# A change to a kernel

A Trainium2 kernel in Tile. Each change is traced through the code before it is run; then its result is given, and at the end why.

## The inputs

From the reference program:

~~~python
D_MODEL = 1024
BATCH = 1
SEQ = 1024
DEPTH = 1
PLE_DIM = 256
GRID_W = 64
H_DIFF = 4
DH_DIFF = 64
DV_DIFF = 2 * DH_DIFF
H_NA = 8
DH_NA = 64
WIN_R = 8
WIN_C = 16
N_BUCKETS = 32
MAX_DIST = 128
Q_BLOCK = 128
W_A = H_DIFF * DV_DIFF
W_B = H_NA * DH_NA
D_MIX = W_A + W_B
SPLITS = (
    2 * H_DIFF * DH_DIFF,
    2 * H_DIFF * DH_DIFF,
    W_A,
    W_A,
    W_B,
    W_B,
    W_B,
    W_B,
)
D_IN = sum(SPLITS)
EPS = 1e-6
NEG = -1e30
kernel_name = "hybrid_diffattn_natten_encoder_layer"
_first_inputs = setup_inputs
_narrow_inputs = setup_inputs
~~~

The reference program's inputs, by name, type and shape:

~~~text
x: float32 [1, 1024, 1024]
p: float32 [1, 1, 1024, 256]
norm_g: float32 [1, 1024]
w_in: float32 [1, 1024, 4096]
w_out: float32 [1, 1024, 1024]
q_norm_a: float32 [1, 64]
k_norm_a: float32 [1, 64]
lam_q1: float32 [1, 64]
lam_k1: float32 [1, 64]
lam_q2: float32 [1, 64]
lam_k2: float32 [1, 64]
subln_g: float32 [1, 128]
t5_bias: float32 [32, 4]
q_norm_b: float32 [1, 64]
k_norm_b: float32 [1, 64]
na_rpb: float32 [1, 8, 15, 31]
w_ple_gate: float32 [1, 1024, 1024]
w_ple_proj: float32 [1, 256, 1024]
~~~

## The kernel

This version passes the check below. Parts that the changes do not touch are left out, as marked.

~~~python
from contextlib import ExitStack
import concourse.bass as bass
import concourse.tile as tile
from concourse import mybir
from concourse._compat import with_exitstack
F32 = mybir.dt.float32
F32R = mybir.dt.float32r
I32 = mybir.dt.int32
AF = mybir.ActivationFunctionType
OP = mybir.AluOpType
DRAM = bass.MemoryType.DRAM
PSUM = bass.MemoryType.PSUM
P = 128
D = 1024
S = 1024
D_IN = 4096
EPS = 1e-6
LAM_INIT = 0.8 - 0.6 * 1.0
BIG = 3.0e38
NB2 = 11
COL = dict(qa=0, ka=512, va=1024, za=1536, qb=2048, kb=2560, vb=3072, zb=3584)
COL0 = (0, 8, 24, 40)
WID = (24, 32, 32, 24)
OSC = 2.0 ** -40
FMAX_SC = 2.0 ** 48 * (1.0 - 2.0 ** -24)
def ap_of(t, off, dims):
    return bass.AP(tensor=t.tensor, offset=t.offset + off, ap=[list(d) for d in dims])
def back(t, off, dims):
    return bass.AP(tensor=t.tensor, offset=t.offset + off, ap=[list(t.ap[0])] + [list(d) for d in dims])
@with_exitstack
def layer_kernel(ctx, tc, x, p, ngr, w_in, w_out, gains, lamv, t5p, rpbp, w_gate, w_ple,
                 onehot, pen, sel, out):
    nc = tc.nc
    sb = ctx.enter_context(tc.tile_pool(name="sb", bufs=1))
    psp = ctx.enter_context(tc.tile_pool(name="psp", bufs=1, space=PSUM))
    dr = ctx.enter_context(tc.tile_pool(name="dr", bufs=1, space=DRAM))
    ctx.enter_context(tc.manual_schedule())
    cnt = [0]
    def nm(s):
        cnt[0] += 1
        return f"{s}_{cnt[0]}"
    def T8(shape, dt=F32, n="t8"):
        return sb.tile(shape, dt, name=nm(n), tag="b8", bufs=16)
    def T4(shape, dt=F32, n="t4"):
        return sb.tile(shape, dt, name=nm(n), tag="b4", bufs=8)
    def TA(shape, dt=F32, n="ta"):
        return sb.tile(shape, dt, name=nm(n), tag="a4", bufs=6)
    def T2(shape, dt=F32, n="t2"):
        return sb.tile(shape, dt, name=nm(n), tag="b2", bufs=NB2)
    def T15(shape, dt=F32, n="t15"):
        return sb.tile(shape, dt, name=nm(n), tag="b2", bufs=NB2)
    def TS(shape, dt=F32, n="ts"):
        return sb.tile(shape, dt, name=nm(n), tag="sm", bufs=16)
    def T16(shape, dt=F32, n="t16"):
        return sb.tile(shape, dt, name=nm(n), tag="s16", bufs=5)
    def TN(shape, dt=F32, n="tn"):
        return sb.tile(shape, dt, name=nm(n), tag="nz", bufs=10)
    def CT(shape, dt=F32, n="c"):
        n = nm(n)
        return sb.tile(shape, dt, name=n, tag=n, bufs=1)
    def PS(shape, n="ps"):
        return psp.tile(shape, F32, name=nm(n), tag="ps", bufs=4)
    def PS2(shape, n="ps2"):
        return psp.tile(shape, F32, name=nm(n), tag="ps2", bufs=2)
    def DT(shape, dt=F32, n="d"):
        n = nm(n)
        return dr.tile(shape, dt, name=n, tag=n, bufs=1)
    def raw(a):
        return a.bitcast(F32) if a.dtype == F32R else a
    def ld(o, i):
        return nc.sync.dma_start(raw(o), raw(i))
    def st(o, i):
        return nc.sync.dma_start(raw(o), raw(i))
    def stp(o, i):
        return nc.gpsimd.dma_start(raw(o), raw(i))
# ... lines 76 to 78 left out
    V = nc.vector
    G = nc.gpsimd
    pt_ = T8([P, 8, 256], n="p")
    wpr = T8([P, 2, D], n="wpr")
    wpv = w_ple.rearrange("(k q) d -> q k d", q=P)
    xts = {}
    def load_p(i):
        ld(pt_[:, 2 * i:2 * i + 2], p[i * 256:i * 256 + 256, :].rearrange("(t q) d -> q t d", q=P))
    def load_x(i):
        xt = T8([P, 2, D], n="x")
        for u in range(2):
            t = 2 * i + u
            ld(xt[:, u], x[t * P:(t + 1) * P, :])
            xts[t] = xt[:, u]
    load_p(0)
    for c in range(2):
        for k in range(2):
            ld(wpr[:, k, c * 512:c * 512 + 512], wpv[:, k, c * 512:c * 512 + 512])
    load_x(0)
    ngb = T4([P, D], n="ngb")
    ld(ngb, ap_of(ngr, 0, [[0, P], [1, D]]))
    gv = CT([P, 5], n="gv")
    ld(gv, gains)
    jp = T15([P, P], I32, "jp")
    G.iota(jp, pattern=[[1, P]], base=0, channel_multiplier=-1)
    idn = CT([P, P], n="idn")
    V.tensor_scalar(idn, jp, 0.0, None, op0=OP.is_equal)
    nhalf = CT([P, 16], n="nhalf")
    V.memset(nhalf, -0.5)
    ones = CT([P, 1], n="ones")
    V.memset(ones, 1.0)
    PAIRS = (("kb", "vb"), ("qb", "ka"), ("va", "qa"))
    SEQ = [(pi, n) for pi in range(3) for n in ("P1", "P2")]
    SEQ += [(pi, n) for pi in range(3) for n in ("P5", "P6", "P7", "P4", "P3")]
    LEFT = dict(P1="A11", P2="A12", P6="S2", P5="S1", P3="S4", P7="S3", P4="A22")
    RIGHT = dict(P1=((0, 0),), P2=((1, 0),), P5=((0, 1), (0, 0)), P6=((1, 1),), P7=((0, 0),), P4=((1, 0),),
                 P3=((1, 1),))
    chunks = [(pi, n, k) for pi, n in SEQ for k in range(4)]
    steps = [(pi, n, h) for pi, n in SEQ for h in range(2)]
    raws = {}
    wts = {}
    tk = {}
    def w_load(j):
        if j >= len(chunks):
            return
        pi, n, k = chunks[j]
        raws[j] = []
        for rh, ch in RIGHT[n]:
            r = T2([P, 512], n="wraw")
            c, r0 = COL[PAIRS[pi][ch]], rh * 512 + k * P
            ld(r, w_in[r0:r0 + P, c:c + 512])
            raws[j].append(r)
    def w_sum(j):
        if j >= len(chunks):
            return
        pi, n, k = chunks[j]
        r = raws[j][0]
        if n == "P5":
            G.tensor_tensor(r, r, raws[j][1], op=OP.subtract)
            tk[1, k] = r
        elif n == "P6":
            G.tensor_tensor(r, r, tk.pop((1, k)), op=OP.subtract)
            tk[2, k] = r
        elif n == "P7":
            G.tensor_tensor(r, tk[2, k], r, op=OP.subtract)
        elif n == "P4":
            G.tensor_tensor(r, r, tk.pop((2, k)), op=OP.subtract)
        raws[j] = r
    def w_split(j):
        if j >= len(chunks):
            return
        r = raws.pop(j)
        w = T4([P, 2, 512], F32R, n="w")
        wts[chunks[j]] = w
        act(w[:, 0], r, AF.Copy)
        V.tensor_tensor(w[:, 1], r, w.bitcast(F32)[:, 0], op=OP.subtract)
    psb = {}
    def step_mm(i, k0, k1):
        pi, pr_, h = steps[i]
        new = pr_ not in ("P2", "P4")
        if new and k0 == 0:
            psb[h] = PS2([P, 2, 512], "ips")
        cont = not new
        lh, ll = XA[LEFT[pr_]]
        for k in range(k0, k1):
            w = wts[pi, pr_, k]
            for u in range(2):
                a = (2 * h + u) * P
                ps = psb[h][:, u]
                mm(ps, lh[:, k, a:a + P], w[:, 0], start=(new and k == 0), stop=False, skip_group_check=cont)
                mm(ps, lh[:, k, a:a + P], w[:, 1], start=False, stop=False, skip_group_check=cont)
                mm(ps, ll[:, k, a:a + P], w[:, 0], start=False, stop=(k == 3), skip_group_check=cont)
    U = {}
    ud = [None] + [DT([P, 4, 512], n="ud") for _ in range(2)]
    def u_reload(pi):
        U[0] = T8([P, 4, 512], n="U0")
        ld(U[0], ud[pi])
    def step_evac(i):
        pi, n, h = steps[i]
        ps = psb[h]
        hs = slice(2 * h, 2 * h + 2)
        if n == "P1" and pi == 0:
            if h == 0:
                U[0] = T8([P, 4, 512], n="U0")
            act(U[0][:, hs], ps, AF.Copy)
            return None
        if n == "P5":
            if h == 0:
                U[1] = T8([P, 4, 512], n="U1")
            act(U[1][:, hs], ps, AF.Copy)
            return None
        if n == "P6":
            V.tensor_tensor(U[0][:, hs], ps, U[0][:, hs], op=OP.add)
            G.tensor_tensor(U[1][:, hs], U[1][:, hs], U[0][:, hs], op=OP.add)
            return None
        c = TA([P, 2, 512], n="C")
        if n == "P1":
            act(c, ps, AF.Copy)
            pst.append(lambda: st(ud[pi][:, hs], c))
            return None
        if n == "P2":
            act(c, ps, AF.Copy)
        else:
            V.tensor_tensor(c, ps, U[n != "P4"][:, hs], op=OP.add)
        return PAIRS[pi][n in ("P7", "P3")], (0 if n in ("P2", "P3") else 4) + 2 * h, c
    wph = T8([P, 2, D], F32R, n="wph")
    wpl = T8([P, 2, D], F32R, n="wpl")
    def split_ple(c):
        cs = slice(c * 512, c * 512 + 512)
        for k in range(2):
            act(wph[:, k, cs], wpr[:, k, cs], AF.Copy)
            (G if c else V).tensor_tensor(wpl[:, k, cs], wpr[:, k, cs], wph.bitcast(F32)[:, k, cs], op=OP.subtract)
    def warm(n):
        ps = PS([P, P], "warm")
        for i in range(n):
            mm(ps, idn, idn, start=True, stop=True)
    ppd = [DT([P, D], n="ppd") for _ in range(8)]
    phl = {}
    po = {}
    pst = []
    def ple_t(t):
        tp = PS([P, 2, P], "tp")
        for k in range(2):
            nc.tensor.transpose(tp[:, k], pt_[:, t, k * P:(k + 1) * P], idn)
        h = T15([P, 2, P], F32R, "ph")
        l = T15([P, 2, P], F32R, "pl")
        act(h, tp, AF.Copy)
        V.tensor_tensor(l, tp, h.bitcast(F32), op=OP.subtract)
        phl[t] = (h, l)
    def ple_mm(t, c0=0, c1=2):
        h, l = phl[t]
        if c0 == 0:
            po[t] = TA([P, D], n="pp")
        o = po[t]
        for c in range(c0, c1):
            cs = slice(c * 512, c * 512 + 512)
            ps = PS([P, 512], "pps")
            for i, (a, w) in enumerate(((h, wph), (l, wph), (h, wpl))):
                for k in range(2):
                    mm(ps, a[:, k], w[:, k, cs], start=(i + k == 0), stop=(i + k == 3))
            if c == 0:
                act(o[:, cs], ps, AF.Copy, scale=0.5)
            else:
                V.tensor_scalar(o[:, cs], ps, 0.5, None, op0=OP.mult)
        if c1 == 2:
            pst.append(lambda: st(ppd[t], o))
    def ple_st():
        while pst:
            pst.pop(0)()
    XA = {}
    a21d = DT([P, 2, 4, 512], F32R, n="a21")
    def x_tiles(*names):
        for n in names:
            XA[n] = (T8([P, 4, 512], F32R, n="xh"), T8([P, 4, 512], F32R, n="xl"))
    def xq(kc, hf):
        return XA["A%d%d" % (hf + 1, kc // 4 + 1)]
    def xh(kc, a, b):
        return xq(kc, a // 512)[0][:, kc % 4, a % 512:a % 512 + b - a]
    def xl(kc, a, b):
        return xq(kc, a // 512)[1][:, kc % 4, a % 512:a % 512 + b - a]
    xhats = {}
    def x_norm(t):
        xt = xts.pop(t)
        ss = TS([P, 1], n="xss")
        hat = TA([P, D], n="xhat")
        act(hat, xt, AF.Square, accum_out=ss)
        ms = TS([P, 1], n="xms")
        V.tensor_scalar(ms, ss, 1.0 / D, EPS, op0=OP.mult, op1=OP.add)
        rs = TS([P, 1], n="xrs")
        G.tensor_tensor(rs, ms, nhalf[:, 0:1], op=OP.pow)
        V.scalar_tensor_tensor(hat, xt, rs, ngb, op0=OP.mult, op1=OP.mult)
        xhats[t] = hat
    def split(n, ts, src, low):
        h, l = XA[n]
        act(h[:, :, ts], src, AF.Copy)
        low.tensor_tensor(l[:, :, ts], src, h.bitcast(F32)[:, :, ts], op=OP.subtract)
    def x_trans(t):
        hat = xhats.pop(t)
        u = t % 4
        ts = slice(u * P, u * P + P)
        pt = [PS([P, 4, P], "xtp") for _ in range(2)]
        for b in range(2):
            for k in range(4):
                kc = 4 * b + k
                nc.tensor.transpose(pt[b][:, k], hat[:, kc * P:(kc + 1) * P], idn)
        if t < 4:
            split("A11", ts, pt[0], V)
            split("A12", ts, pt[1], V)
            return
        a21 = T2([P, 4, P], n="xa21")
        s1 = T2([P, 4, P], n="xs")
        act(a21, pt[0], AF.Copy)
        sp = TA([P, 2, 4, P], F32R, n="a21s")
        act(sp[:, 0], pt[0], AF.Copy)
        V.tensor_tensor(s1, pt[1], a21, op=OP.add)
        split("A22", ts, pt[1], V)
        split("S1", ts, s1, V)
        V.tensor_tensor(sp[:, 1], a21, sp.bitcast(F32)[:, 0], op=OP.subtract)
        pst.append(lambda: st(a21d[:, :, :, ts], sp))
        xs[t] = (a21, s1)
    xs = {}
    def x_sums1(t):
        ts = slice((t % 4) * P, (t % 4) * P + P)
        a21, s = xs[t]
        f = lambda n, i: XA[n][i].bitcast(F32)[:, :, ts]
        G.tensor_tensor(s, s, f("A11", 0), op=OP.subtract)
        G.tensor_tensor(s, s, f("A11", 1), op=OP.subtract)
        G.tensor_tensor(a21, f("A11", 0), a21, op=OP.subtract)
        G.tensor_tensor(a21, a21, f("A11", 1), op=OP.add)
    def x_sums2(t):
        ts = slice((t % 4) * P, (t % 4) * P + P)
        a21, s = xs[t]
        f = lambda n, i: XA[n][i].bitcast(F32)[:, :, ts]
        split("S2", ts, s, V)
        split("S3", ts, a21, V)
        G.tensor_tensor(s, f("A12", 0), s, op=OP.subtract)
        G.tensor_tensor(s, s, f("A12", 1), op=OP.add)
    def x_sums3(t):
        ts = slice((t % 4) * P, (t % 4) * P + P)
        split("S4", ts, xs.pop(t)[1], V)
    def x_reload():
        XA["A21"] = (T8([P, 4, 512], F32R, n="xh"), T8([P, 4, 512], F32R, n="xl"))
        for i in range(2):
            ld(XA["A21"][i], a21d[:, i])
    qkd = {n: (DT([4, P, S], F32R, n=n + "h"), DT([4, P, S], F32R, n=n + "l")) for n in ("qa", "ka", "qb", "kb")}
    vad = (DT([S, 512], F32R, n="vah"), DT([S, 512], F32R, n="val"))
    vbd = DT([S, 512], n="vb")
    gk = CT([P, 2], n="gk")
    g64 = lambda v: v.rearrange("p u (g d) -> p (u g) d", d=64)
    def qk_norm1(ps):
        ss = T16([P, 16], n="qss")
        for u in range(2):
            sq = T2([P, 512], n="sq")
            act(sq, ps[:, u], AF.Square)
            V.tensor_reduce(ss[:, 8 * u:8 * u + 8], sq.rearrange("p (g d) -> p g d", d=64), op=OP.add,
                            axis=mybir.AxisListType.X)
        ms = T16([P, 16], n="qms")
        V.tensor_scalar(ms, ss, 1.0 / 64, EPS, op0=OP.mult, op1=OP.add)
        rs = T16([P, 16], n="qrs")
        G.tensor_tensor(rs, ms, nhalf, op=OP.pow)
        return ps, rs
    def qk_norm2(ps, rs):
        V.tensor_tensor(g64(ps), g64(ps), rs[:, :, None].to_broadcast([P, 16, 64]), op=OP.mult)
    def qk_trans(n, t0, qn, us=(0, 1)):
        if us[0] == 0:
            qst[0] = TA([P, 4, 256], F32R, "sth"), TA([P, 4, 256], F32R, "stl")
        sh, sl = qst[0]
        for u in us:
            tp = PS([P, 4, P], "qtp")
            for g in range(4):
                nc.tensor.transpose(tp[:, g], qn[:, u, g * P:(g + 1) * P], idn)
            if n == "qb":
                i0 = lambda r: tp.rearrange("p g (r j c) -> p g r j c", r=2, j=4)[:, :, r]
                sel_ = lambda s, r: s.rearrange("p g (j r c) -> p g j r c", j=4, r=4)[:, :, :, 2 * u + r]
                for r in range(2):
                    act(sel_(sh, r), i0(r), AF.Copy)
                for r in range(2):
                    V.tensor_tensor(sel_(sl, r), i0(r), sel_(sh.bitcast(F32), r), op=OP.subtract)
            else:
                cs = slice(u * P, u * P + P)
                if n[0] == "k":
                    sc = gk[:, 0:1] if n == "ka" else gk[:, 1:2]
                    act(sh[:, :, cs], tp, AF.Copy, scale=sc)
                    V.scalar_tensor_tensor(sl[:, :, cs], tp, sc, sh.bitcast(F32)[:, :, cs],
                                           op0=OP.mult, op1=OP.subtract)
                else:
                    act(sh[:, :, cs], tp, AF.Copy)
                    low = lambda cs=cs, tp=tp: V.tensor_tensor(sl[:, :, cs], tp, sh.bitcast(F32)[:, :, cs],
                                                               op=OP.subtract)
                    if len(us) == 1:
                        zl.append(low)
                    else:
                        low()
        if us[-1] == 1:
            pst.append(lambda: qk_store(n, t0, sh, sl))
    qst = {}
    def qk_store(n, t0, sh, sl):
        for s, d in zip((sh, sl), qkd[n]):
            if n == "qb":
                q4, r0 = t0 // 4, 4 * ((t0 // 2) % 2)
                for g in range(4):
                    st(ap_of(d, g * P * S + q4 * 512 + r0 * 16, [[S, P], [128, 4], [1, 64]]),
                       s[:, g].rearrange("p (j m) -> p j m", j=4))
            else:
                st(d[:, :, t0 * P:(t0 + 2) * P].rearrange("g p s -> p g s"), s)
    def v_evac(n, t0, c):
        if n == "vb":
            pst.append(lambda: st(vbd[t0 * P:(t0 + 2) * P, :].rearrange("(u q) d -> q u d", q=P), c))
        else:
            h = TA([P, 2, 512], F32R, "vah")
            act(h, c, AF.Copy)
            V.tensor_tensor(c, c, h.bitcast(F32), op=OP.subtract)
            for d, v in zip(vad, (h, c)):
                pst.append(lambda d=d, v=v: st(d[t0 * P:(t0 + 2) * P, :].rearrange("(u q) d -> q u d", q=P), v))
    t5z = []
    def t5_zero():
        t5z.append(T2([32, P], n="t5t"))
        V.memset(t5z[0], 0.0)
    def lam_loads():
        t5t = t5z[0]
        lv = T15([P, 4, 64], n="lv")
        ld(lv, ap_of(lamv, 0, [[0, P], [64, 4], [1, 64]]))
        ld(t5t[:, 0:4], t5p)
        selt = T2([32, 256], n="sel")
        ld(selt, sel)
        return lv, t5t, selt
    nlam = CT([P, 1], n="nlam")
    btd = DT([4, 2048], n="btd")
    def lam_and_t5():
        lv, t5t, selt = lam_in
        pr = T15([P, 2, 64], n="lpr")
        V.tensor_tensor(pr, lv[:, 0:4:2], lv[:, 1:4:2], op=OP.mult)
        dt_ = TS([P, 2], n="ldot")
        V.tensor_reduce(dt_, pr, op=OP.add, axis=mybir.AxisListType.X)
        V.tensor_scalar(dt_, dt_, 88.0, None, op0=OP.min)
        ex = TS([P, 2], n="lex")
        act(ex, dt_, AF.Exp)
        lm = TS([P, 1], n="lam")
        V.tensor_tensor(lm, ex[:, 0:1], ex[:, 1:2], op=OP.subtract)
        V.tensor_scalar(lm, lm, LAM_INIT, -1.0, op0=OP.add, op1=OP.mult)
        V.tensor_scalar(nlam, lm, 1e25, -1e25, op0=OP.min, op1=OP.max)
        bt = [T4([4, D], n="bt") for _ in range(2)]
        ps = PS([P, 512], "t5ps")
        mm(ps[:, 0:256], t5t, selt, start=True, stop=True)
        act(bt[0][:, 896:1024], ps[0:4, 0:128], AF.Copy)
        act(bt[1][:, 0:128], ps[0:4, 128:256], AF.Copy)
        V.tensor_copy(bt[0][:, 0:896], ps[0:4, 0:1].to_broadcast([4, 896]))
        V.tensor_copy(bt[1][:, 128:1024], ps[0:4, 255:256].to_broadcast([4, 896]))
        for g in range(2):
            st(btd[:, g * D:(g + 1) * D], bt[g])
    zraw = {}
    zw = {}
    def z_load(col):
        r = T4([P, 8, P], n="zraw")
        ld(r, w_in[:, col:col + P].rearrange("(k q) d -> q k d", q=P))
        zraw[col] = r
    def z_split(col, k0=0, k1=8):
        r = zraw[col]
        if k0 == 0:
            zw[col] = T8([P, 2, 8, P], F32R, n="zw")
        w = zw[col]
        act(w[:, 0, k0:k1], r[:, k0:k1], AF.Copy)
        def low():
            V.tensor_tensor(w[:, 1, k0:k1], r[:, k0:k1], w.bitcast(F32)[:, 0, k0:k1], op=OP.subtract)
        zl.append(low)
    zl = []
    zp = []
    def z_low():
        while zl:
            zl.pop(0)()
    def z_fin():
        while zp:
            zp.pop(0)()
    def z_mm(col, us):
        z_low()
        w = zw[col]
        for hf in range(2):
            a, b = hf * 512, hf * 512 + 512
            ps = PS([P, 512], "zps")
            for kc in range(8):
                mm(ps, w[:, 0, kc], xh(kc, a, b), start=(kc == 0), stop=False)
# ... lines 460 to 465 left out
            def fin(th=th, ps=ps, hf=hf):
                V.scalar_tensor_tensor(th, th, 1.0, ps, op0=OP.add, op1=OP.mult)
                us[hf] = th
                if col < COL["qb"]:
                    st(uad[(col - COL["za"]) // P][:, hf * 512:hf * 512 + 512], th)
# ... lines 471 to 474 left out
    kb = {}
    qb = {}
    Rt = {}
    Vw = {}
    def load_k(pr):
        k1 = T8([P, 2, S], F32R, n="K1")
        h, l = qkd["kb"]
        for (dst, s) in ((k1[0:64], h), (k1[64:128], l), (K2[pr % 2][0:64], h)):
            ld(dst, s[pr].rearrange("(h d) s -> d h s", h=2))
        kb[pr] = k1
    def load_q(pr, R):
        q1 = T4([P, 2, 512], F32R, n="Q1")
        h, l = qkd["qb"]
        for (dst, s) in ((q1[0:64], h), (q1[64:128], h), (Q2[R][0:64], l)):
            ld(dst, s[pr, :, R * 512:(R + 1) * 512].rearrange("(h d) s -> d h s", h=2))
        qb[pr, R] = q1
    def load_r(pr):
        r = []
        for h in range(2):
            t = TA([P, 752], n="R")
            ld(t, ap_of(rpbp, (2 * pr + h) * 23 * 48 + 1, [[48, 8], [1, 16], [1, 752]]))
            r.append(t)
        Rt[pr] = r
    def load_v(pr, R, j):
        w = WID[j]
        v = T15([P, 3, P], n="Vw")
        for m in range(3):
            r0 = 4 * R + 4 * m
            ld(v[0:4 * w, m], ap_of(vbd, (r0 * 64 + COL0[j]) * 512 + pr * P, [[64 * 512, 4], [512, w], [1, P]]))
        Vw[pr, R, j] = v
    na = {}
    def na_s(pr, R, j):
        w = WID[j]
        n = 12 * w
        r0 = 4 if R else 0
        pss = PS2([P, 2, 512], "nsp")
        for h in range(2):
            for i, (q, k) in enumerate(((qb[pr, R], kb[pr]), (Q2[R], K2[pr % 2]))):
                kv = k[:, h].rearrange("p (r c) -> p r c", c=64)[:, r0:r0 + 12, COL0[j]:COL0[j] + w]
                mm(pss[:, h, 0:n].rearrange("p (r c) -> p r c", c=w), q[:, h, j * P:(j + 1) * P], kv,
                   start=(i == 0), stop=(i == 1))
        na[pr, R, j] = pss
    def na_e(pr, R, j):
        w = WID[j]
        n = 12 * w
        U0 = 0 if R else 4
        V0 = 8 if j == 0 else 0
        pss = na[pr, R, j]
        s = TA([P, 2, 384], n="nas")
        z = TN([P, 2], n="naz")
        m = TN([P, 2], n="nam")
        na[pr, R, j] = (s, z)
        for h in range(2):
            V.tensor_tensor_reduce(out=s[:, h, 0:n].rearrange("p (r c) -> p r c", c=w),
                                   in0=pss[:, h, 0:n].rearrange("p (r c) -> p r c", c=w),
                                   in1=back(Rt[pr][h][:, :], (15 - U0) * 48 + 31 - V0, [[-48, 12], [-1, w]]),
                                   scale=-1.0, scalar=BIG,
                                   op0=OP.add, op1=OP.min, accum_out=m[:, h:h + 1])
            act(s[:, h, 0:n], s[:, h, 0:n], AF.Exp, bias=m[:, h:h + 1], scale=-1.0, accum_out=z[:, h:h + 1])
    def na_n(pr, R, j):
        n = 12 * WID[j]
        s, z = na[pr, R, j]
        rz = TN([P, 2], n="narz")
        V.reciprocal(rz, z)
        for h in range(2):
            V.tensor_scalar(s[:, h, 0:n], s[:, h, 0:n], rz[:, h:h + 1], None, op0=OP.mult)
    pts = {}
    def na_t(pr, R, j):
        k4 = 4 * WID[j]
        s = na.pop((pr, R, j))[0]
        tp = PS2([P, 2, 512], "ntp")
        for h in range(2):
            for m in range(3):
                nc.tensor.transpose(tp[0:k4, h, m * P:(m + 1) * P], s[:, h, m * k4:(m + 1) * k4], idn)
        o = T4([P, 2, 3, P], n="PT")
        act(o[0:k4].rearrange("p h m q -> p h (m q)"), tp[0:k4, :, 0:384], AF.Copy)
        pts[pr, R, j] = o
    ybt = {}
    ub = {}
    def na_pv(pr, R, j):
        k4 = 4 * WID[j]
        r = pts.pop((pr, R, j))
        v = Vw.pop((pr, R, j))
        ps = PS([P, P], "npv")
        for m in range(3):
            for h in range(2):
                mm(ps[64 * h:64 * h + 64], v[0:k4, m, 64 * h:64 * h + 64], r[0:k4, h, m],
                   start=(m == 0), stop=(m == 2))
        pvs[pr, R, j] = ps
    pvs = {}
    def na_y(pr, R, j):
        ps = pvs.pop((pr, R, j))
        y = T15([P, 8, 16], n="nay")
        view = lambda a: a.rearrange("p (R r j c) -> p R r j c", R=2, r=8, j=4)[:, R, :, j]
        V.tensor_tensor(y, ps.rearrange("p (r c) -> p r c", c=16),
                        ub[pr][R].rearrange("p (r j c) -> p r j c", r=8, j=4)[:, :, j], op=OP.mult)
        if (R, j) == (0, 0):
            ybt[pr] = T8([P, 2, S], F32R, n="yb")
        t = ybt[pr]
        act(view(t[:, 0]), y, AF.Copy)
        G.tensor_tensor(view(t[:, 1]), y, view(t.bitcast(F32)[:, 0]), op=OP.subtract)
        if (R, j) == (1, 3):
            for i in range(2):
# ... lines 578 to 580 left out
    def na_consts_k():
        for _ in range(2):
            k = T8([P, 2, S], F32R, n="K2")
            for h in range(2):
                cast(k[64:128, h], pen)
            K2.append(k)
    def na_consts_q():
        for R in range(2):
            q = T4([P, 2, 512], F32R, n="Q2")
            for h in range(2):
                cast(q[64:128, h], onehot[:, R * 512:(R + 1) * 512])
            Q2.append(q)
    def load_r0():
        t = T8([P, 2, 752], n="R0")
        Rt[0] = [t[:, h] for h in range(2)]
        for h in range(2):
            ld(t[:, h], ap_of(rpbp, h * 23 * 48 + 1, [[48, 8], [1, 16], [1, 752]]))
    sclw = CT([P, 2], n="sclw")
    wor = {}
    def load_wout(half, kc):
        r = T4([P, D], n="wor")
        ld(r, w_out[half * 512 + kc * P:half * 512 + (kc + 1) * P, :])
        wor[half, kc] = r
    def split_wout(half, kc):
        g, k = divmod(kc, 2)
        if k == 0:
            wo[half, g] = (T8([P, 2, D], F32R, n="woh"), T8([P, 2, D], F32R, n="wol"))
        h, l = wo[half, g]
        sc = sclw[:, half:half + 1]
        r = wor.pop((half, kc))
        act(h[:, k], r, AF.Copy, scale=sc)
        zl.append(lambda: V.scalar_tensor_tensor(l[:, k], r, sc, h.bitcast(F32)[:, k], op0=OP.mult, op1=OP.subtract))
    kd = {}
    qd = {}
    vd = {}
    Td = {}
    def load_kd(h):
        k = T8([P, 2, S], F32R, n="K")
        for i in range(2):
            ld(k[64 * i:64 * i + 64], qkd["ka"][i][h].rearrange("(m d) s -> d m s", m=2))
        kd[h] = k
    def load_qd(h, hf):
        r = []
        for i in range(2):
            q = T4([P, 2, 512], F32R, n="Q")
            for g in range(2):
                ld(q[64 * g:64 * g + 64], qkd["qa"][i][h, :, hf * 512:(hf + 1) * 512].rearrange("(m d) s -> d m s", m=2))
            r.append(q)
        qd[h, hf] = r
    def load_vd(h):
        r = []
        for i in range(2):
            v = T4([P, 8, P], F32R, n="V")
            ld(v, vad[i][:, h * P:(h + 1) * P].rearrange("(k q) d -> q k d", q=P))
            r.append(v)
        vd[h] = r
    def load_t(h):
        t = T8([P, 1920], n="T")
        ld(t, ap_of(btd, h * 2048, [[1, P], [1, 1920]]))
        Td[h] = t
    wo = {}
    def early():
        load_kd(0)
        load_qd(0, 0)
        load_t(0)
    zseq = [("zb", 0), ("zb", 1), ("za", 0), ("zb", 2), ("za", 1), ("zb", 3), ("za", 2), ("za", 3)]
    def z_stream():
        for i, (n, g) in enumerate(zseq):
            col = COL[n] + g * P
            if i + 2 < len(zseq):
                z_load(COL[zseq[i + 2][0]] + zseq[i + 2][1] * P)
            u = {}
# ... lines 653 to 655 left out
            for c in z_mm(col, u):
                k += 1
                if k in (8, 12) and i + 1 < len(zseq):
                    z_split(COL[zseq[i + 1][0]] + zseq[i + 1][1] * P, k - 8, k - 4)
                yield c
    zs = z_stream()
    done = [0]
    def fill(n):
        z_low()
        while done[0] < n:
            c = next(zs, None)
            if c is None:
                return
            done[0] += c
    units = [(pr, R, j) for pr in range(4) for R in range(2) for j in range(4)]
    def pre(i):
        if i >= len(units):
            return
        pr, R, j = units[i]
        if j == 0:
            if R == 0:
                load_q(pr, 1)
            elif pr + 1 < 4:
                load_q(pr + 1, 0)
        if (R, j) == (0, 2) and pr + 1 < 4:
            load_k(pr + 1)
        if (R, j) == (1, 2) and pr + 1 < 4:
            load_r(pr + 1)
        if i + 2 < len(units):
            load_v(*units[i + 2])
    LA = 8
    w_load(0)
    w_load(1)
    load_p(1)
    w_load(2)
    w_load(3)
    load_x(1)
    load_p(2)
    load_p(3)
    load_x(2)
    warm(4)
    ple_t(0)
    warm(4)
    split_ple(0)
    ple_t(1)
    split_ple(1)
    x_tiles("A11", "A12", "A22")
    for j in range(4):
        w_sum(j)
    x_norm(0)
    ple_mm(0)
    ple_t(2)
    w_split(0)
    x_norm(1)
    ple_mm(1)
    ple_t(3)
    w_split(1)
    x_trans(0)
    ple_mm(2)
    ple_st()
    w_split(2)
    x_trans(1)
    x_norm(2)
    ple_mm(3)
    ple_st()
    w_split(3)
    load_x(3)
    for j in range(4, LA):
        w_load(j)
    w_sum(4)
    w_sum(5)
    x_norm(3)
    for i in range(2):
        V.tensor_scalar(gk[:, i:i + 1], gv[:, 2 * i:2 * i + 1], gv[:, 2 * i + 1:2 * i + 2], 0.125,
                        op0=OP.mult, op1=OP.mult)
    def s0():
        ple_t(4)
        x_trans(2)
        ple_mm(4)
        x_norm(4)
        x_trans(3)
    def s1():
        ple_t(5)
        ple_mm(5)
        x_norm(5)
        ple_t(6)
        ple_t(7)
    def s2():
        x_norm(6)
        ple_mm(6)
        x_norm(7)
        ple_mm(7)
        x_tiles("S1")
        x_trans(4)
    def s3():
        x_trans(5)
        x_tiles("S2", "S3")
        x_sums1(4)
    def s4():
        x_sums2(4)
        x_trans(6)
        x_sums1(5)
    def s5():
        x_tiles("S4")
        x_sums3(4)
        x_sums2(5)
        x_trans(7)
        x_sums1(6)
    def s6():
        x_sums3(5)
        x_sums2(6)
        x_sums1(7)
    def s7():
        x_sums3(6)
        x_sums2(7)
    NS = len(steps)
    hooks = {
        0: s0, 1: s1, 2: s2, 3: s3, 4: s4, 5: s5, 6: s6, 7: s7, 8: lambda: x_sums3(7),
        20: lambda: (u_reload(1), t5_zero()),
        22: lambda: lam_in.extend(lam_loads()),
        24: lambda: lam_and_t5(),
        30: lambda: u_reload(2),
        NS - 7: x_reload,
        NS - 5: lambda: na_consts_k(),
        NS - 3: lambda: (load_k(0), load_r0()),
        NS - 2: lambda: (na_consts_q(), load_q(0, 0), z_load(COL["zb"])),
        NS - 1: lambda: (load_v(0, 0, 0), load_v(0, 0, 1), z_split(COL["zb"], 0, 4), z_split(COL["zb"], 4, 8),
                         pre(0), z_load(COL["zb"] + P)),
    }
    lam_in = []
    normed = []
    for i in range(len(steps) + 2):
        w_load(LA + 2 * i)
        if i < len(steps):
            step_mm(i, 0, 2)
        ready, normed = normed, []
        got = step_evac(i - 1) if 0 < i <= len(steps) else None
        w_split(4 + 2 * i)
        for n, t0, c, rs in ready:
            qk_norm2(c, rs)
        if got:
            n, t0, c = got
            if n[0] == "v":
                v_evac(n, t0, c)
            else:
                normed.append((n, t0, c, qk_norm1(c)[1]))
        w_load(LA + 1 + 2 * i)
        if i in hooks:
            hooks[i]()
        if i < len(steps):
            step_mm(i, 2, 3)
        if i == len(steps):
            na_s(*units[0])
            na_e(*units[0])
            na_n(*units[0])
        for n, t0, c, rs in ready:
            qk_trans(n, t0, c)
        w_split(5 + 2 * i)
        w_sum(6 + 2 * i)
        w_sum(7 + 2 * i)
        if i < len(steps):
            step_mm(i, 3, 4)
        ple_st()
    z_low()
    ple_st()
    V.tensor_scalar(sclw[:, 0:1], gv[:, 4:5], 0.5 * (1.0 - LAM_INIT), None, op0=OP.mult)
    V.memset(sclw[:, 1:2], 0.5)
    yaT = []
    xpd = [DT([P, D], n="xpd") for _ in range(8)]
    def load_yb(t):
        yt = T4([P, 2, 4, P], F32R, n="ybt")
        for i in range(2):
            ld(yt[:, i], ybd[i][:, :, t * P:(t + 1) * P].rearrange("g p s -> p g s"))
        return yt
    def load_xr(t, c):
        xt = T2([P, 512], n="xr")
        ld(xt, x[t * P:(t + 1) * P, c * 512:(c + 1) * 512])
        return xt
    def outb():
        nxt = load_yb(0)
        xn = load_xr(0, 0)
        yield 0
        woh, wol = [wo[1, g][0] for g in range(2)], [wo[1, g][1] for g in range(2)]
        for t in range(8):
# ... lines 840 to 842 left out
            for c in range(2):
                cs = slice(c * 512, c * 512 + 512)
                xt = xn
                if (t, c) != (7, 1):
                    xn = load_xr(t + c, 1 - c)
                ps = PS([P, 512], "obp")
                for k in range(4):
                    wh, wl = woh[k // 2][:, k % 2, cs], wol[k // 2][:, k % 2, cs]
# ... lines 851 to 853 left out
                    if k < 3:
                        yield 3
                ev = T2([P, 512], n="oev")
                act(ev, ps, AF.Copy)
                G.tensor_tensor(ev, ev, xt, op=OP.add)
                st(xpd[t][:, cs], ev)
                yield 3
    ob = outb()
    def fillb(n):
        while n > 0:
            c = next(ob, None)
            if c is None:
                return
            n -= c
    sd = {}
    def d_s(i, m):
# ... lines 870 to 876 left out
        ps = PS2([P, S], "dsp")
        for c in range(2):
            cs = slice(c * 512, c * 512 + 512)
            for g in range(2):
                mm(ps[:, cs], q[g][:, m, u * P:(u + 1) * P], k[:, cs], start=(g == 0), stop=(g == 1))
        tls.append(ps)
    def d_e(i, m):
        h, qt = divmod(i, 8)
        tls, z = sd[i]
        ps = tls[m]
        s = TA([P, S], n="s")
        mx = TS([P, 1], n="dm")
        tls[m] = (s,)
        V.tensor_tensor_reduce(out=s, in0=ps, in1=back(Td[h][:, :], 1919 - (896 - P * qt), [[-1, S]]), scale=-1.0,
                               scalar=BIG, op0=OP.add, op1=OP.min, accum_out=mx)
        act(s, s, AF.Exp, bias=mx, scale=-1.0, accum_out=z[:, m:m + 1])
    rzs = {}
    def d_a(i):
        (s1, s2), z = [v[0] for v in sd[i][0]], sd[i][1]
        if i % 2 == 0:
            rzs[i // 2] = TS([P, 2, 2], n="drz")
        rz = rzs[i // 2][:, i % 2]
        V.reciprocal(rz, z)
        c = TS([P, 1], n="dc")
        V.tensor_scalar(c, rz[:, 1:2], z[:, 0:1], nlam, op0=OP.mult, op1=OP.mult)
        act(s2, s2, AF.Copy, scale=c)
        G.tensor_tensor(s1, s1, s2, op=OP.add)
    aT = {}
    tps = {}
    def d_t(i, g):
        if i % 2 == 0 and g == 0:
            aT[i // 2] = (T8([P, 8, 256], F32R, n="aTh"), T8([P, 8, 256], F32R, n="aTl"))
        ah, al = aT[i // 2]
        s1 = sd[i][0][0][0]
        if g:
            sd.pop(i)
        cs = slice((i % 2) * P, (i % 2) * P + P)
        tp = PS([P, 4, P], "dtp")
        for k in range(4):
            kc = 4 * g + k
            nc.tensor.transpose(tp[:, k], s1[:, kc * P:(kc + 1) * P], idn)
        act(ah[:, 4 * g:4 * g + 4, cs], tp, AF.Copy)
        tps[i, g] = tp
    def d_l(i, g):
        ah, al = aT[i // 2]
        cs = slice((i % 2) * P, (i % 2) * P + P)
        V.tensor_tensor(al[:, 4 * g:4 * g + 4, cs], tps.pop((i, g)), ah.bitcast(F32)[:, 4 * g:4 * g + 4, cs],
                        op=OP.subtract)
    pvst = {}
    uts = {}
    def load_u(pi):
        h, q2 = divmod(pi, 4)
        uts[pi] = T15([P, 256], n="ut")
        ld(uts[pi], uad[h, :, q2 * 256:(q2 + 1) * 256])
    def d_pv(pi, k0):
        h, q2 = divmod(pi, 4)
        ah, al = aT[pi]
        vh, vl = vd[h]
        if k0 == 0:
            pvst[pi] = (PS([P, 512], "dpv"), uts.pop(pi))
        ps = pvst[pi][0][:, 0:256]
        for k in range(k0, k0 + 4):
# ... lines 939 to 941 left out
        if k0:
            aT.pop(pi)
    def d_pv2(pi):
        pb, ut = pvst[pi]
        ps = pb[:, 0:256]
        oc = T15([P, 256], n="oc")
        V.tensor_tensor(oc, ps, ut, op=OP.mult)
        sq = T15([P, 256], n="osq")
        act(sq, ps, AF.Square, scale=OSC)
        pvst[pi] = (oc, sq)
    fst = {}
    def d_ss(pi):
        oc, sq = pvst[pi]
        ps = PS([P, 512], "dss")
        for j in range(2):
            mm(ps[:, j:j + 1], sq[:, j * P:(j + 1) * P], ones, start=True, stop=True)
        fst[pi] = ps
    def d_f(pi):
        t = TS([P, 2], n="ft")
        V.tensor_tensor(t, fst[pi][:, 0:2], rzs[pi][:, :, 0], op=OP.mult)
        fst[pi] = t
    def d_f2(pi):
        f = TS([P, 2], n="f")
        t = fst[pi]
        r1 = rzs.pop(pi)[:, :, 0]
        G.tensor_tensor(t, t, r1, op=OP.mult)
        ind = TS([P, 2], n="ind")
        G.tensor_scalar(ind, t, FMAX_SC, OSC, op0=OP.is_le, op1=OP.mult)
        G.tensor_scalar(t, t, 1.0 / P, EPS * OSC * OSC, op0=OP.mult, op1=OP.add)
        G.tensor_tensor(f, t, nhalf[:, 0:2], op=OP.pow)
        G.tensor_tensor(ind, ind, r1, op=OP.mult)
        G.tensor_tensor(f, f, ind, op=OP.mult)
        fst[pi] = f
    def d_fb(pi):
        f = fst[pi]
        pb = PS([P, 512], "dfb")
        ps = pb[:, 0:256].rearrange("p (a b) -> p a b", a=2)
        for j in range(2):
            nc.tensor.transpose(ps[:, j], f[:, j:j + 1].to_broadcast([P, P]), idn)
        fst[pi] = pb
    def d_y(pi):
        h, q2 = divmod(pi, 4)
        oc, _ = pvst.pop(pi)
        ps = fst.pop(pi)[:, 0:256]
        y = T15([P, 256], n="y")
        V.tensor_tensor(y, oc, ps, op=OP.mult)
        if q2 == 0 and h % 2 == 0:
            yaT.append((T8([P, 2, S], F32R, n="yah"), T8([P, 2, S], F32R, n="yal")))
        yh, yl = yaT[h // 2]
        cs = slice(q2 * 256, q2 * 256 + 256)
        act(yh[:, h % 2, cs], y, AF.Copy)
        G.tensor_tensor(yl[:, h % 2, cs], y, yh.bitcast(F32)[:, h % 2, cs], op=OP.subtract)
# ... lines 994 to 996 left out
    def load_wg(kc):
        wgr[kc] = T4([P, D], n="wgr")
        ld(wgr[kc], w_gate[kc * P:(kc + 1) * P, :])
    def split_wg(kc):
        if kc % 2 == 0:
            wgh.append(T8([P, 2, D], F32R, n="wgh"))
            wgl.append(T8([P, 2, D], F32R, n="wgl"))
        r = wgr.pop(kc)
        h, l = wgh[kc // 2], wgl[kc // 2]
        act(h[:, kc % 2], r, AF.Copy)
        zl.append(lambda: V.tensor_tensor(l[:, kc % 2], r, h.bitcast(F32)[:, kc % 2], op=OP.subtract))
# ... lines 1008 to 1023 left out
        V.tensor_tensor(xt, pss, xt, op=OP.add)
        x1[t] = xt
    def x1_trans(t):
        xt = x1[t]
        h = T4([P, 8, P], F32R, n="x1h")
        l = T4([P, 8, P], F32R, n="x1l")
        for g in range(2):
            tp = PS([P, 4, P], "x1p")
            for k in range(4):
                kc = 4 * g + k
                nc.tensor.transpose(tp[:, k], xt[:, kc * P:(kc + 1) * P], idn)
            act(h[:, 4 * g:4 * g + 4], tp, AF.Copy)
            V.tensor_tensor(l[:, 4 * g:4 * g + 4], tp, h.bitcast(F32)[:, 4 * g:4 * g + 4], op=OP.subtract)
        x1T[t] = (h, l)
# ... lines 1038 to 1055 left out
    NI = 32
    def pre_d(i):
        if i >= NI:
            return
        h, qt = divmod(i, 8)
        if qt == 1:
            load_qd(h, 1)
        if qt == 3:
            load_vd(h)
        if qt == 5 and h + 1 < 4:
            load_qd(h + 1, 0)
            load_kd(h + 1)
            load_t(h + 1)
    NU = len(units)
    RATE = 10.0
# ... lines 1071 to 1102 left out
    NP = NI // 2
# ... lines 1104 to 1118 left out
    WSPLIT = {(4, 0): [(1, 2)], (4, 1): [(1, 3)], (31, 0): [(0, 0)], (31, 1): [(0, 1)], (32, 0): [(0, 2)], (32, 1): [(0, 3)]}
# ... lines 1120 to 1204 left out
def kernel(**inputs):
# ... lines 1206 to 1225 left out
    for n, v in arr.items():
# ... lines 1227 to 1229 left out
        args.append(nc.dram_tensor(f"in_{n}_dram", v.shape, dt, kind="ExternalInput").ap())
    args.append(nc.dram_tensor("out_0_dram", (S, D), F32, kind="ExternalOutput").ap())
# ... lines 1232 to 1236 left out
~~~

## The check

Each version is built for the chip and then run in the instruction-level simulator with its race detector on. The run must end, and the outputs must be finite and agree with the reference within bounds. A version can fail by a data race, a semaphore race, a deadlock, NaN or inf, wrong values, a read of memory that it has not written, or a refusal by the build. The simulator fills memory that was never written with NaN and refuses most reads of bytes that still belong to an earlier tile. Tile gives a tile its slot at its first write; tiles of one tag take their slots in the order in which the code first writes them, while other ready work may be reordered; a deadlock over slots is found when the kernel is built.

## Change 1, to the kernel above

~~~diff
--- before.py
+++ after.py
@@ -107,12 +107,11 @@
     V.memset(nhalf, -0.5)
     ones = CT([P, 1], n="ones")
     V.memset(ones, 1.0)
-    PAIRS = (("kb", "vb"), ("qb", "ka"), ("va", "qa"))
-    SEQ = [(pi, n) for pi in range(3) for n in ("P1", "P2")]
-    SEQ += [(pi, n) for pi in range(3) for n in ("P5", "P6", "P7", "P4", "P3")]
+    PAIRS = (("kb", "vb"), ("ka", "qa"), ("qb", "va"))
+    SEQ = [(pi, "P2") for pi in range(3)]
+    SEQ += [(pi, n) for pi in range(3) for n in ("P1", "P6", "P7", "P4", "P5", "P3")]
     LEFT = dict(P1="A11", P2="A12", P6="S2", P5="S1", P3="S4", P7="S3", P4="A22")
-    RIGHT = dict(P1=((0, 0),), P2=((1, 0),), P5=((0, 1), (0, 0)), P6=((1, 1),), P7=((0, 0),), P4=((1, 0),),
-                 P3=((1, 1),))
+    RIGHT = dict(P1=((0, 0),), P2=((1, 0),), P6=((1, 1), (0, 1)), P7=(), P4=((1, 0),), P5=((1, 1),), P3=())
     chunks = [(pi, n, k) for pi, n in SEQ for k in range(4)]
     steps = [(pi, n, h) for pi, n in SEQ for h in range(2)]
     raws = {}
@@ -132,30 +131,44 @@
         if j >= len(chunks):
             return
         pi, n, k = chunks[j]
-        r = raws[j][0]
-        if n == "P5":
-            G.tensor_tensor(r, r, raws[j][1], op=OP.subtract)
-            tk[1, k] = r
-        elif n == "P6":
-            G.tensor_tensor(r, r, tk.pop((1, k)), op=OP.subtract)
-            tk[2, k] = r
+        if n == "P6":
+            r, o = raws[j]
+            G.tensor_tensor(r, r, o, op=OP.subtract)
+            t = tk["b11", k]
+            G.tensor_tensor(t, t, r, op=OP.add)
+            tk["t3", k], tk["t2", k] = r, t
+            raws[j] = t
         elif n == "P7":
-            G.tensor_tensor(r, tk[2, k], r, op=OP.subtract)
+            raws[j] = tk.pop(("t3", k))
         elif n == "P4":
-            G.tensor_tensor(r, r, tk.pop((2, k)), op=OP.subtract)
-        raws[j] = r
+            r = raws[j][0]
+            G.tensor_tensor(r, r, tk["t2", k], op=OP.subtract)
+            raws[j] = r
+        elif n == "P5":
+            r, t = raws[j][0], tk.pop(("t2", k))
+            G.tensor_tensor(t, r, t, op=OP.subtract)
+            tk["b22", k] = r
+            raws[j] = t
+        elif n == "P3":
+            raws[j] = tk.pop(("b22", k))
+        else:
+            raws[j] = raws[j][0]
     def w_split(j):
         if j >= len(chunks):
             return
+        pi, n, k = chunks[j]
         r = raws.pop(j)
+        if n == "P1":
+            tk["b11", k] = r
         w = T4([P, 2, 512], F32R, n="w")
         wts[chunks[j]] = w
         act(w[:, 0], r, AF.Copy)
-        V.tensor_tensor(w[:, 1], r, w.bitcast(F32)[:, 0], op=OP.subtract)
+        low = G if n in ("P1", "P3") and (pi, n) != (0, "P1") else V
+        low.tensor_tensor(w[:, 1], r, w.bitcast(F32)[:, 0], op=OP.subtract)
     psb = {}
     def step_mm(i, k0, k1):
         pi, pr_, h = steps[i]
-        new = pr_ not in ("P2", "P4")
+        new = pr_ in ("P2", "P1", "P5")
         if new and k0 == 0:
             psb[h] = PS2([P, 2, 512], "ips")
         cont = not new
@@ -168,39 +181,37 @@
                 mm(ps, lh[:, k, a:a + P], w[:, 0], start=(new and k == 0), stop=False, skip_group_check=cont)
                 mm(ps, lh[:, k, a:a + P], w[:, 1], start=False, stop=False, skip_group_check=cont)
                 mm(ps, ll[:, k, a:a + P], w[:, 0], start=False, stop=(k == 3), skip_group_check=cont)
-    U = {}
-    ud = [None] + [DT([P, 4, 512], n="ud") for _ in range(2)]
-    def u_reload(pi):
-        U[0] = T8([P, 4, 512], n="U0")
-        ld(U[0], ud[pi])
+    X, Y = {}, {}
+    ud = [DT([P, 4, 512], n="ud") for _ in range(3)]
+    c11 = {}
+    def u_load(i):
+        pi, n, h = steps[i]
+        c11[h] = TA([P, 2, 512], n="C")
+        ld(c11[h], ud[pi][:, 2 * h:2 * h + 2])
     def step_evac(i):
         pi, n, h = steps[i]
         ps = psb[h]
         hs = slice(2 * h, 2 * h + 2)
-        if n == "P1" and pi == 0:
+        if n in ("P6", "P7"):
+            u, b = (X, "X") if n == "P6" else (Y, "Y")
             if h == 0:
-                U[0] = T8([P, 4, 512], n="U0")
-            act(U[0][:, hs], ps, AF.Copy)
+                u[0] = T8([P, 4, 512], n=b)
+            act(u[0][:, hs], ps, AF.Copy)
             return None
-        if n == "P5":
-            if h == 0:
-                U[1] = T8([P, 4, 512], n="U1")
-            act(U[1][:, hs], ps, AF.Copy)
-            return None
-        if n == "P6":
-            V.tensor_tensor(U[0][:, hs], ps, U[0][:, hs], op=OP.add)
-            G.tensor_tensor(U[1][:, hs], U[1][:, hs], U[0][:, hs], op=OP.add)
-            return None
+        if n == "P1":
+            c = c11.pop(h)
+            V.tensor_tensor(c, ps, c, op=OP.add)
+            return PAIRS[pi][0], 2 * h, c
         c = TA([P, 2, 512], n="C")
-        if n == "P1":
+        if n == "P2":
             act(c, ps, AF.Copy)
             pst.append(lambda: st(ud[pi][:, hs], c))
             return None
-        if n == "P2":
+        if n == "P4":
             act(c, ps, AF.Copy)
-        else:
-            V.tensor_tensor(c, ps, U[n != "P4"][:, hs], op=OP.add)
-        return PAIRS[pi][n in ("P7", "P3")], (0 if n in ("P2", "P3") else 4) + 2 * h, c
+            return PAIRS[pi][0], 4 + 2 * h, c
+        V.tensor_tensor(c, ps, (Y if n == "P5" else X)[0][:, hs], op=OP.add)
+        return PAIRS[pi][1], (4 if n == "P5" else 0) + 2 * h, c
     wph = T8([P, 2, D], F32R, n="wph")
     wpl = T8([P, 2, D], F32R, n="wpl")
     def split_ple(c):
@@ -286,7 +297,7 @@
             split("A12", ts, pt[1], V)
             return
         a21 = T2([P, 4, P], n="xa21")
-        s1 = T2([P, 4, P], n="xs")
+        s1 = xsum[0][:, u]
         act(a21, pt[0], AF.Copy)
         sp = TA([P, 2, 4, P], F32R, n="a21s")
         act(sp[:, 0], pt[0], AF.Copy)
@@ -295,27 +306,30 @@
         split("S1", ts, s1, V)
         V.tensor_tensor(sp[:, 1], a21, sp.bitcast(F32)[:, 0], op=OP.subtract)
         pst.append(lambda: st(a21d[:, :, :, ts], sp))
-        xs[t] = (a21, s1)
+        xs[t] = a21
     xs = {}
+    xsum = []
+    def xv(t):
+        ts = slice((t % 4) * P, (t % 4) * P + P)
+        return ts, xsum[0][:, t % 4], lambda n, i: XA[n][i].bitcast(F32)[:, :, ts]
     def x_sums1(t):
-        ts = slice((t % 4) * P, (t % 4) * P + P)
-        a21, s = xs[t]
-        f = lambda n, i: XA[n][i].bitcast(F32)[:, :, ts]
+        ts, s, f = xv(t)
+        a21 = xs[t]
         G.tensor_tensor(s, s, f("A11", 0), op=OP.subtract)
         G.tensor_tensor(s, s, f("A11", 1), op=OP.subtract)
         G.tensor_tensor(a21, f("A11", 0), a21, op=OP.subtract)
         G.tensor_tensor(a21, a21, f("A11", 1), op=OP.add)
+    def x_splits(t):
+        ts, s, f = xv(t)
+        split("S2", ts, s, V)
+        split("S3", ts, xs.pop(t), V)
     def x_sums2(t):
-        ts = slice((t % 4) * P, (t % 4) * P + P)
-        a21, s = xs[t]
-        f = lambda n, i: XA[n][i].bitcast(F32)[:, :, ts]
-        split("S2", ts, s, V)
-        split("S3", ts, a21, V)
+        ts, s, f = xv(t)
         G.tensor_tensor(s, f("A12", 0), s, op=OP.subtract)
         G.tensor_tensor(s, s, f("A12", 1), op=OP.add)
-    def x_sums3(t):
-        ts = slice((t % 4) * P, (t % 4) * P + P)
-        split("S4", ts, xs.pop(t)[1], V)
+    def x_split4(t):
+        ts, s, f = xv(t)
+        split("S4", ts, s, V)
     def x_reload():
         XA["A21"] = (T8([P, 4, 512], F32R, n="xh"), T8([P, 4, 512], F32R, n="xl"))
         for i in range(2):
@@ -328,7 +342,7 @@
     def qk_norm1(ps):
         ss = T16([P, 16], n="qss")
         for u in range(2):
-            sq = T2([P, 512], n="sq")
+            sq = PS([P, 512], "sq")
             act(sq, ps[:, u], AF.Square)
             V.tensor_reduce(ss[:, 8 * u:8 * u + 8], sq.rearrange("p (g d) -> p g d", d=64), op=OP.add,
                             axis=mybir.AxisListType.X)
@@ -687,12 +701,11 @@
     w_load(0)
     w_load(1)
     load_p(1)
+    load_x(1)
     w_load(2)
     w_load(3)
-    load_x(1)
     load_p(2)
     load_p(3)
-    load_x(2)
     warm(4)
     ple_t(0)
     warm(4)
@@ -707,6 +720,9 @@
     ple_t(2)
     w_split(0)
     x_norm(1)
+    load_x(2)
+    w_load(4)
+    w_load(5)
     ple_mm(1)
     ple_t(3)
     w_split(1)
@@ -720,7 +736,7 @@
     ple_st()
     w_split(3)
     load_x(3)
-    for j in range(4, LA):
+    for j in range(6, LA):
         w_load(j)
     w_sum(4)
     w_sum(5)
@@ -732,8 +748,8 @@
         ple_t(4)
         x_trans(2)
         ple_mm(4)
+        x_trans(3)
         x_norm(4)
-        x_trans(3)
     def s1():
         ple_t(5)
         ple_mm(5)
@@ -741,40 +757,52 @@
         ple_t(6)
         ple_t(7)
     def s2():
+        x_tiles("S1")
+        xsum.append(T8([P, 4, 4, P], n="xsum"))
+        x_trans(4)
+        ple_mm(6)
         x_norm(6)
-        ple_mm(6)
+    def s3():
+        x_tiles("S2", "S3")
+        x_trans(5)
+        x_sums1(4)
         x_norm(7)
         ple_mm(7)
-        x_tiles("S1")
-        x_trans(4)
-    def s3():
-        x_trans(5)
-        x_tiles("S2", "S3")
-        x_sums1(4)
     def s4():
-        x_sums2(4)
+        x_splits(4)
         x_trans(6)
         x_sums1(5)
     def s5():
-        x_tiles("S4")
-        x_sums3(4)
-        x_sums2(5)
+        x_splits(5)
         x_trans(7)
         x_sums1(6)
     def s6():
-        x_sums3(5)
+        x_splits(6)
+        x_sums1(7)
+        x_tiles("S4")
+        u_load(6)
+    def s7():
+        x_splits(7)
+        x_sums2(4)
+        u_load(7)
+    def s8():
+        x_sums2(5)
         x_sums2(6)
-        x_sums1(7)
-    def s7():
-        x_sums3(6)
+        x_split4(4)
+    def s9():
         x_sums2(7)
+        x_split4(5)
+        x_split4(6)
     NS = len(steps)
     hooks = {
-        0: s0, 1: s1, 2: s2, 3: s3, 4: s4, 5: s5, 6: s6, 7: s7, 8: lambda: x_sums3(7),
-        20: lambda: (u_reload(1), t5_zero()),
+        0: s0, 1: s1, 2: s2, 3: s3, 4: s4, 5: s5, 6: s6, 7: s7, 8: s8, 9: s9, 10: lambda: x_split4(7),
+        18: lambda: u_load(18),
+        19: lambda: u_load(19),
+        20: lambda: t5_zero(),
         22: lambda: lam_in.extend(lam_loads()),
         24: lambda: lam_and_t5(),
-        30: lambda: u_reload(2),
+        30: lambda: u_load(30),
+        31: lambda: u_load(31),
         NS - 7: x_reload,
         NS - 5: lambda: na_consts_k(),
         NS - 3: lambda: (load_k(0), load_r0()),
@@ -790,7 +818,6 @@
             step_mm(i, 0, 2)
         ready, normed = normed, []
         got = step_evac(i - 1) if 0 < i <= len(steps) else None
-        w_split(4 + 2 * i)
         for n, t0, c, rs in ready:
             qk_norm2(c, rs)
         if got:
@@ -799,7 +826,9 @@
                 v_evac(n, t0, c)
             else:
                 normed.append((n, t0, c, qk_norm1(c)[1]))
+        w_split(4 + 2 * i)
         w_load(LA + 1 + 2 * i)
+        ple_st()
         if i in hooks:
             hooks[i]()
         if i < len(steps):
@@ -808,14 +837,13 @@
             na_s(*units[0])
             na_e(*units[0])
             na_n(*units[0])
+        w_split(5 + 2 * i)
+        w_sum(LA - 2 + 2 * i)
+        w_sum(LA - 1 + 2 * i)
+        if i < len(steps):
+            step_mm(i, 3, 4)
         for n, t0, c, rs in ready:
             qk_trans(n, t0, c)
-        w_split(5 + 2 * i)
-        w_sum(6 + 2 * i)
-        w_sum(7 + 2 * i)
-        if i < len(steps):
-            step_mm(i, 3, 4)
-        ple_st()
     z_low()
     ple_st()
     V.tensor_scalar(sclw[:, 0:1], gv[:, 4:5], 0.5 * (1.0 - LAM_INIT), None, op0=OP.mult)
~~~

### Trace

1. The diff, hunk by hunk.
   - `PAIRS`, `SEQ` and `RIGHT` change: P2 for all three pairs comes first, then P1, P6, P7, P4, P5, P3 per pair. That gives 21 groups, 84 chunks and 42 steps. P6 loads two tiles per chunk; P7 and P3 load none.
   - `w_sum` and `w_split` keep `b11`, `t3`, `t2` and `b22` in `b2` tiles. Some low splits move to G.
   - `step_mm` opens a PSUM tile at P2, P1 and P5. `step_evac` uses X and Y (`b8`) and `u_load` (`a4`).
   - `s1` in `x_trans` moves from `b2` to one `b8` tile, `xsum`. `sq` moves from `b2` to PSUM tag `ps`.
   - The hooks s0 to s9 are rearranged. `w_split`, `ple_st` and `qk_trans` move within the main loop.

2. Is the algebra right? For P6, `r` is B22-B12 (T3) and `t` is B11+T3 (T2). P7 takes T3. P4 is B21-T2, P5 is B22-T2, P3 is B22. The bank of P1 accumulates M1, then +M6 (X), then +M7 (Y), then A22(B21-T2), which gives C21. P5 opens a new bank: M5+Y gives C22, and with P3 added, M5+M3+X gives C12. P1 plus the stored P2 gives C11. The destinations `PAIRS[pi][0]` and `PAIRS[pi][1]` with their row offsets match, so the values are correct.

3. Do the PSUM continuations hold? P6 h=0 is step 8. Its first matmul follows `step_evac(6)`, which loop 7 issued, so the read of P1 comes before the accumulation. `new and k == 0` alone starts a group, and each `ips` half is a full 2 KiB bank, so no start clears a neighbour. The Trainium skill's PSUM page says that flag-less matmuls add where the bit is set, and it is set here.

4. Is `sq` legal in PSUM? ACT writes fp32 there and V reduces from it as its only PSUM tensor; both engines have PSUM access. The new G low splits read the SBUF tiles `r` and `w`. No G operand is in PSUM.

5. Are the left operands ready? Step 8 reads S2 tiles 4 and 5, which s4 and s5 split; step 9 reads 6 and 7, from s6 and s7. Step 16 reads S4, finished by hook 10. Step 1 reads A12 tiles 2 and 3, from s0 in loop 0. `u_load(6)` in s6 reads `ud[0]`, whose store is queued by loop 1, and its use is `c11.pop(0)` in loop 7. These close.

6. Does `b8` (16 slots) fit? `xq` still needs A11, A12, A21 and A22 later. By loop 9: A11, A12, A22, S1, S2, S3 and S4 are 14, plus `xsum` and X makes 16. Y comes at loop 11, after `x_split4(7)` in loop 10 ends `xsum`. At loop 35 A21 takes the slots of S2, last read in step 33. At loop 37 K2 takes those of S3. At loop 39 K1 and R0 wait for S1, whose last reader, step 39, needs neither load. It fits.

7. Does `b4` (8 slots) fit? Chunks 0 to 3, `ngb` and chunks 4 to 6 make 8. Chunk 7 in loop 1 takes the slot of chunk 0, released by `step_mm(1, 0, 2)`. Chunk 11 in loop 3 takes that of chunk 4. It fits.

8. Does `b2` (`NB2=11`) fit? Counting in code order from loop 2: raws 8 to 11 and the `ph`, `pl` of t=6 and 7 make 8. Loop 2 loads 12 and 13, splits 8 and 9, writes `xa21` of t=4, and ends t=6: 7 are live. Loop 3 loads 14 and 15, splits 10 and 11, writes `xa21` of t=5, and ends t=7: 6 are live, namely 12 to 15 and a21(4), a21(5).

9. Loop 4: chunks 16 and 17 are P6, two tiles each, so 10. `x_splits(4)` frees one and `x_trans(6)` takes one: 10. `w_split(12)` and `w_split(13)` free nothing, since `tk["b11", k] = r` keeps the tile for `w_sum(16)` and `w_sum(17)`.

10. Loop 5: `w_load(18)` wants two more, 12 against 11. Its second tile can wait for a21(5), which `x_splits(5)` releases; that work does not need the load. `w_load(19)` wants two more, before the hook in code order. They can have the `o` tiles of 16 and 17 once `w_sum(16)` and `w_sum(17)` run on G at the end of loop 5. On G, only `x_sums1(6)` from s5 stands before these, and its inputs exist. So the loads alone do not lock.

11. Next in the tag is `a21 = T2(...)` in `x_trans(7)`, in s5, first written by `act(a21, pt[0], AF.Copy)`. With both sums granted, these are live: 12 to 15 (four), T3 of 16 and 17 (two), both tiles of 18 and of 19 (four), and a21(6). That is 11, so a21(7) has no slot.

12. Who could release one? One candidate is `x_splits(6)` in s6, but its first instruction, `act(h[:, :, ts], ...)`, is on ACT behind the blocked copy. The other is `w_sum(18)` on G at the end of loop 6, behind s6's `x_sums1(7)`. That one reads `xsum[0][:, 3]` and `xs[7]`, both made from a21(7). V is held in `x_trans(7)` too, at `V.tensor_tensor(s1, pt[1], a21, ...)`. With each engine in code order, which `tc.manual_schedule()` suggests, ACT waits for G or for itself and G waits for ACT: a cycle.

13. Could reordering open it? If the scheduler may lift `x_splits(6)` over the waiting work on ACT and V, or `w_sum(18)` over that on G, the slot comes free, since the inputs of both are ready. The printed lines do not settle how far that goes. The earlier code kept this stretch within 11: single-tile chunks were loaded there, and about 10 tiles were live in loop 5.

14. Is the steady state the same? In loop 17, chunks 36 to 39 and the pairs of 40 to 43 total 12. `w_sum(40)` in that loop releases one without needing the last load, and no other `b2` tile stands between. That one resolves. Only the first pair, with the `xa21` tiles mixed in, closes a cycle.

15. Weighing: algebra, PSUM, `b8` and `b4` close. The `b2` demand of 12 at `x_trans(7)` has its releases behind the waiting work on ACT and on G. The forecast is a slot deadlock found at build; the remaining chance of a pass rests on reordering within an engine. Left-out parts such as `z_mm` lie after this point and do not bear on it.

Verdict before the run: it deadlocks (chance of passing: 30 in 100).

### Result

The version deadlocked.

~~~text
DeadlockException: Deadlock detected!
Tile xa21_212_819 (needed by I-820, InstActivation from kernel.py::301) is waiting for a slot of tag 'b2' of pool 'sb' (bufs=11); all of that tag's slots are held by wraw_150_525, wraw_154_545, wraw_170_612, wraw_174_632, wraw_191_705, wraw_196_727, wraw_203_777, wraw_204_779, wraw_208_799, wraw_209_801, xa21_200_748.
If the tiles on a line above must be live at the same time, raise bufs= for their tag or give some of them another tag.
  line 1260, in kernel: with tile.TileContext(nc) as tc:
~~~

## Trying a fix

Steps 10 to 12 found it: the message's `xa21_212_819` is a21(7), its ten `wraw` holders are chunks 12 to 19, and `xa21_200_748` is a21(6). Moving the four a21 quarters beside `xsum` into `b8` removes them from `b2`; raising `NB2` would cost scarce SBUF.

~~~diff
--- before.py
+++ after.py
@@ -297,5 +297,5 @@
             split("A12", ts, pt[1], V)
             return
-        a21 = T2([P, 4, P], n="xa21")
+        a21 = xsum[1][:, u]
         s1 = xsum[0][:, u]
         act(a21, pt[0], AF.Copy)
@@ -760,4 +760,5 @@
         x_tiles("S1")
         xsum.append(T8([P, 4, 4, P], n="xsum"))
+        xsum.append(T8([P, 4, 4, P], n="xa21"))
         x_trans(4)
         ple_mm(6)
~~~

In loop 5 `b2` now wants 12 only for chunk 19's second tile, and `w_sum(16)` can release one without it. `b8` holds 13 in s2 and 14 once S2 and S3 are written; the a21 tile ends at `x_splits(7)`, before S4 and X bring the tag to 16. The main risk is a later fault hidden so far, such as the loads at loop 22 or an `a4` queue. Chance of passing: 77 in 100.

The patched version passed the check.

The pass confirms that `b2` no longer locks at `x_trans(7)` and that the `b8` and `a4` queues hold under the check; it says nothing of a chip run. The patch cures the fault. It adds no slots, but a21 now holds one 8 KiB slot of `b8` until `x_splits(7)` and loses its release per quarter. Calling `w_sum` ahead of the hooks is another possible mend.

## Why change 1 failed

The deciding rule is the slot wait, given under the check: a first write in a full tag waits until a holder's last use is done, and a cycle of such waits is refused at build. The orders on ACT and G come from the code. Before the change, single-tile chunks and the lack of a kept `b11` left `b2` room for the four a21 tiles.

On a chip. The build stops while the instructions are being ordered, so no program exists and nothing reaches a chip.

The trace in hindsight. Steps 11 and 12 decided it, and both hold: the list in step 11, 4 + 2 + 4 + 1, agrees with the holders in the message. The counts in steps 8 to 10 recount the same. The run of the patched version bears out steps 6, 7 and 14 as well, since nothing else locked once a21 had left `b2`.

Step 13 left one doubt, how far the builder may lift ready work over the waiting work; the message settles that neither `x_splits(6)` nor `w_sum(18)` released a slot here. "which `tc.manual_schedule()` suggests" in step 12 was an inference about the builder, and it fits the result.

To carry over. When a change makes a load take two tiles of a shared tag or keeps tiles alive longer, recount that tag at every other allocation in the same stretch, and check that the next release does not depend on the waiting write's data or, under `tc.manual_schedule()`, stand on its own engine behind the waiting write or behind work that needs that write's data.
